# ScalarE start-up: an early wait on the first chunk's load semaphore and an engine drain ahead of the main activation loop

A Trainium2 kernel in raw Bass, reviewed for correctness before it was run.

## The reference

~~~python
import numpy as np
def setup_inputs():
    batch, seq, dim = 32, 512, 1024
    return {
        "x": np.random.randn(batch, seq, dim).astype(np.float32),
    }
def reference(x: np.ndarray) -> np.ndarray:
    relu_x = np.maximum(x, 0)
    return np.sum(relu_x, axis=-1).astype(np.float32)
import numpy as _np_drawn
_drawn = setup_inputs
def setup_inputs():
    _np_drawn.random.seed(29391719)
    return _drawn()
~~~

## The kernel before

This version passed the check below.

~~~python
import concourse.bass as bass
from concourse import mybir
P = 128
D = 1024
BIG = 16
NB = 3
REGIONS = [1, 111, 16]
CHUNKS = [[(0, 0, 1), (1, 0, 15)]] + [[(1, 16 * c + 15, 16)] for c in range(6)]
ACT_STEPS = [[16], [7, 9], [7, 9], [7, 9], [4, 5, 7], [3, 4, 5]]
DVE_STEPS = [[4, 5, 7], [7, 4, 5], [7, 4, 5], [7, 4, 5], [4, 5, 7], [3, 4, 5]]
TAIL = [8, 4, 2]
CUT = 912
HEAD = 256
def kernel_body(
    nc: bass.Bass,
    x: bass.AP,
    out: bass.AP,
):
    fp32 = mybir.dt.float32
    ALU = mybir.AluOpType
    AF = mybir.ActivationFunctionType
    X = mybir.AxisListType.X
    B, S, _ = x.shape
    J = B * S // P
    NBIG = len(CHUNKS)
    assert BIG * NBIG + sum(TAIL) + 2 == J == sum(REGIONS)
    xr = x.rearrange("b s d -> (b s) d")
    of = out.rearrange("b s -> (b s)")
    start = [sum(REGIONS[:i]) for i in range(len(REGIONS))]
    xv = [
        xr[P * s : P * (s + n), :].rearrange("(p j) d -> p j d", p=P)
        for s, n in zip(start, REGIONS)
    ]
    ov = [of[P * s : P * (s + n)].rearrange("(p j) -> p j", p=P) for s, n in zip(start, REGIONS)]
    buf = nc.alloc_sbuf_tensor("buf", [P, NB, BIG, D], fp32)
    w = D - CUT
    seam = nc.alloc_sbuf_tensor("seam", [P, 2 + w + HEAD + 2], fp32)
    res = nc.alloc_sbuf_tensor("res", [P, J], fp32)
    turned = nc.alloc_sbuf_tensor("turned", [P, 32], fp32)
    n_in = NBIG + len(TAIL) + 3
    s_in = [nc.alloc_semaphore(f"s_in{i}") for i in range(n_in)]
    s_act = nc.alloc_semaphore("s_act")
    s_dve = nc.alloc_semaphore("s_dve")
    s_fact = nc.alloc_semaphore("s_fact")
    s_fdve = nc.alloc_semaphore("s_fdve")
    s_half = nc.alloc_semaphore("s_half")
    s_seam = nc.alloc_semaphore("s_seam")
    s_last = nc.alloc_semaphore("s_last")
    s_turn = nc.alloc_semaphore("s_turn")
    s_store = nc.alloc_semaphore("s_store")
    s_out = nc.alloc_semaphore("s_out")
    sp, act, dve = nc.sync, nc.scalar, nc.vector
    NTWO = len(ACT_STEPS)
    done = [sum(map(len, DVE_STEPS[: c + 1])) for c in range(NTWO)]
    tb = NBIG % NB
    code = nc.main_func.blocks[0].instructions
    arrival = next(
        i
        for i, ins in enumerate(code)
        if ins.engine == mybir.EngineType.SP and type(ins).__name__ == "InstDrain"
    )
    for c in range(NBIG + 1):
        if c >= NB:
            sp.wait_ge(s_dve, done[c - NB])
        if c < NBIG:
            i = 0
            for g, j, n in CHUNKS[c]:
                sp.dma_start(
                    out=buf[:, c % NB, i : i + n, :], in_=xv[g][:, j : j + n, :]
                ).then_inc(s_in[c], 16)
                i += n
                if c == 0:
                    code.insert(arrival, code.pop())
                    arrival += 1
    r = 0
    tail = []
    for i, n in enumerate(TAIL):
        sp.dma_start(out=buf[:, tb, r : r + n, :], in_=xv[-1][:, r : r + n, :]).then_inc(
            s_in[NBIG + i], 16
        )
        tail.append((r, n, s_in[NBIG + i]))
        r += n
    rows = xv[-1].rearrange("p j d -> p (j d)")[:, r * D : (r + 2) * D]
    flat = buf[:, tb, r : r + 2, :].rearrange("p j d -> p (j d)")
    first, second, third = [(0, CUT), (D + D // 2, 2 * D), (D + HEAD, D + D // 2)]
    for k, (lo, hi) in enumerate((first, second, third)):
        sp.dma_start(out=flat[:, lo:hi], in_=rows[:, lo:hi]).then_inc(
            s_in[NBIG + len(TAIL) + k], 16
        )
    sp.dma_start(out=seam[:, 2 : 2 + w + HEAD], in_=rows[:, CUT : D + HEAD]).then_inc(s_seam, 16)
    sp.wait_ge(s_turn, 1)
    sp.dma_start(
        out=of[0:P].rearrange("(k q) -> k q", q=32), in_=turned[0:P:32, 0:32]
    ).then_inc(s_store, 16)
    sp.wait_ge(s_fact, 1)
    sp.wait_ge(s_fdve, 1)
    sp.wait_ge(s_in[-1], 16)
    sp.dma_start(out=ov[1][:, :], in_=res[:, start[1] : start[2]]).then_inc(s_store, 16)
    def on_act(t, acc):
        return act.activation(t, t, AF.Relu, accum_out=acc)
    def on_dve(t, acc):
        return dve.tensor_scalar(
            out=t, in0=t, scalar1=0.0, scalar2=None, op0=ALU.max, op1=ALU.add, accum_out=acc
        )
    def row(c, i):
        return buf[:, c % NB, i, :], res[:, c * BIG + i : c * BIG + i + 1]
    k = 0
    for c in range(NTWO):
        alone = BIG - sum(ACT_STEPS[c])
        act.wait_ge(s_in[c], 16 * len(CHUNKS[c]))
        r = 0
        ready = []
        for n in ACT_STEPS[c]:
            t = buf[:, c % NB, r : r + n, :]
            act.activation(t, t, AF.Relu).then_inc(s_act, 1)
            k += 1
            ready += [k] * n
            r += n
        for i in range(BIG - alone // 2, BIG):
            on_act(*row(c, i))
        if alone:
            dve.wait_ge(s_in[c], 16 * len(CHUNKS[c]))
            for i in range(BIG - alone, BIG - alone // 2):
                on_dve(*row(c, i))
        r = seen = 0
        for n in DVE_STEPS[c]:
            if ready[r + n - 1] > seen:
                seen = ready[r + n - 1]
                dve.wait_ge(s_act, seen)
            dve.tensor_reduce(
                out=res[:, c * BIG + r : c * BIG + r + n],
                in_=buf[:, c % NB, r : r + n, :],
                axis=X,
                op=ALU.add,
            ).then_inc(s_dve, 1)
            r += n
        if c == 1:
            dve.wait_ge(s_dve, done[c])
            dve.transpose(out=turned[:, :], in_=res[:, 0:32]).then_inc(s_turn, 1)
    j0 = NBIG * BIG
    for c in range(NTWO, NBIG):
        act.wait_ge(s_in[c], 16 * len(CHUNKS[c]))
        dve.wait_ge(s_in[c], 16 * len(CHUNKS[c]))
        for i in range(BIG):
            ins = (on_act if i % 2 else on_dve)(*row(c, i))
            if i >= BIG - 2:
                ins.then_inc(s_fact if i % 2 else s_fdve, 1)
    for r, n, s in tail:
        act.wait_ge(s, 16)
        dve.wait_ge(s, 16)
        for i in range(r, r + n):
            f = on_act if (i - r) % 2 else on_dve
            f(buf[:, tb, i, :], res[:, j0 + i : j0 + i + 1])
    lo, hi = first
    act.wait_ge(s_in[-3], 16)
    dve.wait_ge(s_in[-3], 16)
    on_act(flat[:, lo : CUT // 2], seam[:, 0:1]).then_inc(s_half, 1)
    on_dve(flat[:, CUT // 2 : hi], seam[:, 1:2]).then_inc(s_half, 1)
    k = 2 + w
    lo, hi = second
    act.wait_ge(s_in[-2], 16)
    on_act(flat[:, lo:hi], seam[:, k + HEAD : k + HEAD + 1]).then_inc(s_seam, 1)
    lo, hi = third
    dve.wait_ge(s_in[-1], 16)
    on_dve(flat[:, lo:hi], seam[:, k + HEAD + 1 : k + HEAD + 2]).then_inc(s_seam, 1)
    act.wait_ge(s_seam, 16 + 2)
    act.wait_ge(s_half, 2)
    on_act(seam[:, 0:k], res[:, J - 2 : J - 1]).then_inc(s_last, 1)
    dve.wait_ge(s_seam, 16 + 2)
    on_dve(seam[:, k : k + HEAD + 2], res[:, J - 1 : J]).then_inc(s_last, 1)
    sp.wait_ge(s_last, 2)
    sp.dma_start(out=ov[-1][:, :], in_=res[:, start[-1] : J]).then_inc(s_out, 16)
    sp.wait_ge(s_store, 16 * (len(REGIONS) - 1))
    sp.wait_ge(s_out, 16)
_INS = ['x']
_OUTS = [((32, 512), 'float32')]
def kernel(**inputs):
    import numpy as _np
    import concourse.bacc as _bacc
    from concourse import mybir as _mybir
    from concourse.bass_utils import run_bass_kernel_spmd as _run
    nc = _bacc.Bacc("TRN2", target_bir_lowering=False, num_devices=1)
    arrays, args = {}, []
    for name in _INS:
        a = _np.ascontiguousarray(inputs[name])
        if a.dtype.kind in "iu":
            a = a.astype(_np.int64)
        arrays[f"in_{name}_dram"] = a
        args.append(nc.dram_tensor(f"in_{name}_dram", a.shape, _mybir.dt.from_np(a.dtype), kind="ExternalInput").ap())
    for i, (shape, dtype) in enumerate(_OUTS):
        dt = _mybir.dt.from_np(_np.dtype(dtype))
        args.append(nc.dram_tensor(f"out_{i}_dram", shape, dt, kind="ExternalOutput").ap())
    kernel_body(nc, *args)
    r = _run(nc, [arrays], core_ids=[0])
    got = tuple(r.results[0][f"out_{i}_dram"] for i in range(len(_OUTS)))
    return got[0]
~~~

## The change

The kernel sums relu(x) over the last axis, streaming rows through three SBUF buffers with ScalarE doing the relu and VectorE the row sums. The first chunk is loaded by two DMAs: a one-row-per-partition piece, then fifteen rows per partition. The change makes ScalarE wait for the first small piece and drain before it enters the chunk loop, so that the engine is lined up as soon as the first data lands. The loop's own wait for the whole chunk stays as it was.

~~~diff
--- before.py
+++ after.py
@@ -103,8 +103,10 @@
             out=t, in0=t, scalar1=0.0, scalar2=None, op0=ALU.max, op1=ALU.add, accum_out=acc
         )
     def row(c, i):
         return buf[:, c % NB, i, :], res[:, c * BIG + i : c * BIG + i + 1]
+    act.wait_ge(s_in[0], 16)
+    act.drain()
     k = 0
     for c in range(NTWO):
         alone = BIG - sum(ACT_STEPS[c])
         act.wait_ge(s_in[c], 16 * len(CHUNKS[c]))
~~~

## The check

The check is the build for the chip, then a run in the instruction-level simulator with its race detector on. The run must end, and the outputs must be finite and agree with the reference within bounds. The ways it can end:

A. it passes
B. a data race: two accesses to the same memory (SBUF, PSUM or DRAM) that nothing orders, a PSUM bank conflict among them
C. a semaphore race: a wait that different increments can meet, or an increment or clear that is not ordered with a wait and can change what the wait sees
D. deadlock or hang: instructions wait on each other for ever, whether the build finds the cycle, the simulator stops, or the run times out
E. NaN or inf turns up in an output or on the way
F. wrong values: finite, but they differ from the reference by more than the check allows
G. a read of memory that was never written or still holds another tile's data, or an access out of bounds
H. the build refuses the kernel: no space, an operand or instruction that the hardware rules do not allow, or a check of the builder such as low-precision accumulation
I. the chip stops the program with an error

## The review, before the run

**The new wait.** The change adds `act.wait_ge(s_in[0], 16)` and `act.drain()`. `CHUNKS[0]` is `[(0, 0, 1), (1, 0, 15)]`, so two DMAs each carry `.then_inc(s_in[c], 16)` on `s_in[0]`, and its final value is 32. SP issues them back to back with no wait between them.

The first DMA moves 128 × 4 KiB = 512 KiB and the second 7.5 MiB. Both are in flight when ScalarE waits for 16, which is half of the total.

The Trainium skill's page on DMA says a DMA's 16 is made of per-engine increments, that completion is not FIFO per issuing engine, and that two in-flight DMAs sharing one semaphore can fill each other's count. A value of 16 may therefore be the first DMA whole, or 16 − a increments of the first plus a of the second. Even at whole-DMA granularity, either DMA alone meets the threshold. Nothing orders the second DMA's increment against this wait.

**Comparison with the other waits.** Each one in the earlier kernel has a unique set of increments behind it.
- `act.wait_ge(s_in[c], 16 * len(CHUNKS[c]))` asks for 32 when c = 0 and 16 for the single-DMA chunks, always the full total.
- The tail pieces and the `first`, `second`, `third` loads each have their own semaphore.
- `s_store` gets two DMAs, and the wait is `16 * (len(REGIONS) - 1)` = 32, the total.
- `s_seam` waits for 18 = 16 + 1 + 1, `s_half` for 2, `s_last` for 2, all totals.
- `s_act` and `s_dve` are waited on at partial values, but each has one incrementing engine that completes in order.

The new wait is the only partial wait on a semaphore with two unordered DMA producers.

**Data consequences.** None that change values. No access sits between the drain and the loop's wait for 32, so the first `act.activation(t, t, AF.Relu)` on all 16 rows is still covered by both loads. VectorE's first `tensor_reduce` still waits on `s_act`. A wrong value or a data race would need a read between the two waits, and there is none.

**Deadlock.** The semaphore reaches 32 regardless. The two loads are moved ahead of SP's first `InstDrain` and depend on nothing ScalarE does. The drain waits only for earlier ScalarE work. `arrival` is computed, and the `code.pop()` moves are finished, before the new instructions are appended, so the list surgery is unaffected.

**Buffers.** Chunk c reuses slot c % 3 after `sp.wait_ge(s_dve, done[c - NB])`. The tail in slot 1 waits for `done[4]`. Chunk 5's four solo rows are in slot 2, which is not reloaded. These are unchanged.

**Shapes and initialisation.** 16·7 + 14 + 2 = 128 = J, and the regions sum to 128. `res[:, 0:32]` is fully written before the transpose, which has its own wait. `seam` columns 0 and 1 and the last two are written before the final sums read them. These are unchanged.

**Build and numerics.** A drain is an ordinary engine instruction with no operands. The arithmetic is untouched.

**Least trusted place.** `act.wait_ge(s_in[0], 16)`. Its harmlessness to the data does not remove the ambiguity in the semaphore itself. The remaining doubt is whether the race detector treats two DMAs from one SP queue as ordered, or objects only when a later access relies on the wait. The repair would be a separate semaphore for the one-row load, or dropping the wait in favour of the existing one for 32.

Chances: A 24%, B 2%, C 69%, D 2%, E 0.5%, F 0.5%, G 0.5%, H 1%, I 0.5%.

Forecast: C.

## The result

The version failed with a semaphore race.

~~~text
SemaphoreRace: Activation (I-76) waits for semaphore $100 s_in0 >= 16, which can be met by SP (I-49) (incremented it to 16) and also by SP (I-50) (incremented it to 32): on hardware the wait may pass after either.
~~~

## The repair

A later version passed the same check. Against the failing version:

~~~diff
--- before.py
+++ after.py
@@ -39,6 +39,7 @@
     turned = nc.alloc_sbuf_tensor("turned", [P, 32], fp32)
     n_in = NBIG + len(TAIL) + 3
     s_in = [nc.alloc_semaphore(f"s_in{i}") for i in range(n_in)]
+    s_row = nc.alloc_semaphore("s_row")
     s_act = nc.alloc_semaphore("s_act")
     s_dve = nc.alloc_semaphore("s_dve")
     s_fact = nc.alloc_semaphore("s_fact")
@@ -67,7 +68,7 @@
             for g, j, n in CHUNKS[c]:
                 sp.dma_start(
                     out=buf[:, c % NB, i : i + n, :], in_=xv[g][:, j : j + n, :]
-                ).then_inc(s_in[c], 16)
+                ).then_inc(s_in[c] if i or c else s_row, 16)
                 i += n
                 if c == 0:
                     code.insert(arrival, code.pop())
@@ -104,12 +105,11 @@
         )
     def row(c, i):
         return buf[:, c % NB, i, :], res[:, c * BIG + i : c * BIG + i + 1]
-    act.wait_ge(s_in[0], 16)
-    act.drain()
+    act.wait_ge(s_row, 16)
     k = 0
     for c in range(NTWO):
         alone = BIG - sum(ACT_STEPS[c])
-        act.wait_ge(s_in[c], 16 * len(CHUNKS[c]))
+        act.wait_ge(s_in[c], 16)
         r = 0
         ready = []
         for n in ACT_STEPS[c]:
@@ -121,7 +121,7 @@
         for i in range(BIG - alone // 2, BIG):
             on_act(*row(c, i))
         if alone:
-            dve.wait_ge(s_in[c], 16 * len(CHUNKS[c]))
+            dve.wait_ge(s_in[c], 16)
             for i in range(BIG - alone, BIG - alone // 2):
                 on_dve(*row(c, i))
         r = seen = 0
@@ -141,8 +141,8 @@
             dve.transpose(out=turned[:, :], in_=res[:, 0:32]).then_inc(s_turn, 1)
     j0 = NBIG * BIG
     for c in range(NTWO, NBIG):
-        act.wait_ge(s_in[c], 16 * len(CHUNKS[c]))
-        dve.wait_ge(s_in[c], 16 * len(CHUNKS[c]))
+        act.wait_ge(s_in[c], 16)
+        dve.wait_ge(s_in[c], 16)
         for i in range(BIG):
             ins = (on_act if i % 2 else on_dve)(*row(c, i))
             if i >= BIG - 2:
~~~

## Which parts matter

Each of these was run through the same check:

- the repair without its part at lines 107 to 108 (from `act.wait_ge(s_in[0], 16)`) of the failing version: passed the check
- the repair without its part at lines 124 to 124 (from `dve.wait_ge(s_in[c], 16 * len(CHUNKS[c]))`) of the failing version: passed the check
- the repair without its part at lines 144 to 145 (from `act.wait_ge(s_in[c], 16 * len(CHUNKS[c]))`) of the failing version: passed the check
- only the part of the repair at lines 112 to 112 (from `act.wait_ge(s_in[c], 16 * len(CHUNKS[c]))`) of the failing version: read memory that it had not written, or went out of bounds ("RuntimeError: Attempt to read data for sbuf tensor buf (id: 6) accessed memory that's partially uninitialized")
- the repair without its part at lines 70 to 70 (from `).then_inc(s_in[c], 16)`) of the failing version: deadlocked ("DeadlockException: Deadlock detected! / simulate(): machine quiescent with 15 timeline(s) still parked — deadlock: /   core 0 I-104: parked on DeviceAcquire { device: Engine { engine: DVE, component: WAIT_STAGE }, role: OTHER, parts: DeviceParts { mask: 65535, mode: 0 } }")
- the repair without its part at lines 112 to 112 (from `act.wait_ge(s_in[c], 16 * len(CHUNKS[c]))`) of the failing version: deadlocked ("DeadlockException: Deadlock detected! / simulate(): machine quiescent with 27 timeline(s) still parked — deadlock: /   core 0 I-101: parked on DeviceAcquire { device: Engine { engine: Activation, component: WAIT_STAGE }, role: OTHER, parts: DeviceParts { mask: 65535, mode: 0 } }")

## Why

**The fault.** Chunk 0 is `[(0, 0, 1), (1, 0, 15)]`, so SP issues two loads for it. Both end in `.then_inc(s_in[c], 16)` with c = 0. `s_in[0]` therefore goes to 16 and then to 32, and SP puts no wait between the two loads.

The change adds `act.wait_ge(s_in[0], 16)`, whose threshold is half of that total. Either load alone supplies 16, so the value does not say which one has finished.

The message says this directly. I-49 took the semaphore to 16 and I-50 took it to 32, and the wait I-76 "may pass after either". In code order I-49 is the one-row load and I-50 the fifteen-row load. I-76 is the new line, since ScalarE's only other wait on `s_in[0]` asks for `16 * len(CHUNKS[c])` = 32. A wait for 32 needs both increments and leaves nothing open. The earlier version had only that wait on `s_in[0]`, and it passed.

**What the repair does.** `.then_inc(s_in[c] if i or c else s_row, 16)` gives the one-row load its own semaphore. `s_in[0]` then has one producer and a final value of 16. The loop's wait must fall from 32 to 16 with it.

The runs show that these two edits belong together.
- Without line 70, both loads still feed `s_in[0]` and nothing increments `s_row`. ScalarE's `act.wait_ge(s_row, 16)` stands ahead of all its relus and never passes. VectorE's first wait in chunk 0 is on `s_act`, which those relus raise, so it waits behind ScalarE. The check reports a deadlock.
- Without line 112, ScalarE passes `s_row` and then waits for 32 on a semaphore that stops at 16. This also deadlocks.
- With line 112 alone, both waits on `s_in[0]` ask for 16 while two loads feed it. ScalarE starts relu on 16 rows before they are all loaded, and the run reads uninitialised `buf`. In the failing version the wait for 32 was what protected the data.

The allocation of `s_row` is needed because line 70 names it. Leaving it out was not run.

**What does not matter to the check.** Lines 124 and 144 to 145 change no number. At line 124, `alone` is nonzero only for chunk 5, and lines 144 to 145 run only for chunk 6. Both chunks have one load, so the old expression is already 16. The runs without these parts passed.

The drain is not the cause. The repair without its part at lines 107 to 108 keeps the drain and the old wait, and it passed, because `s_in[0]` then has a single producer.

**Cure or silence.** The full repair is a cure: each of chunk 0's two loads has its own semaphore, and ScalarE waits for both loads at their full counts. The variant without lines 107 to 108 also passes, but there nothing waits on `s_row`. Row 0 of the chunk is then read on the strength of the other load's completion. That removes the message without a wait on `s_row`.

**Not settled.** Why the detector raised no data race in that variant is not shown. It may treat loads from one SP queue as ordered for data, or it may miss the case. Deleting only the new wait and keeping the drain was not run.

## On a chip

In the failing version the early wait could pass at a mixed count, since the Trainium skill's page "DMA: Bandwidth & Descriptors" says that two DMAs in flight on one semaphore can fill each other's count. By the code this would not spoil values, because only `act.drain()` stands between it and the wait for 32 that covers both loads, so here only the checker objects. No chip run of the variant that never waits on `s_row` is shown.

## The review in hindsight

The review was right. What decided it was setting the threshold against the semaphore's total: two loads make 32, the new wait asks for 16, and "either DMA alone meets the threshold". Comparing this with every other partial wait then singled out the new line. The review also kept the data question apart, noting that the loop's wait for 32 still covered the reads; the run with line 112 alone bears that out.

It left open whether the checker objects only when a later access relies on the wait. The result answers no: no read stood between this wait and the next.

There is one real flaw, in the suggested repair. "A separate semaphore for the one-row load" is incomplete as written. With that load moved away, `s_in[0]` stops at 16, so the loop's wait for 32 must be lowered too. The run without line 112 deadlocked on exactly this.

## What to carry to other kernels

When a wait is added on an existing semaphore, add up all its increments and ask which subsets reach the threshold. If several DMAs that nothing orders feed it, a threshold below their full total does not say which of them have landed, and the checker here refused such a threshold even though no read depended on it. When one producer moves to a new semaphore, change the old semaphore's thresholds and add a wait on the new one in the same edit: missing a threshold deadlocked here, while missing the new wait passed the check, though nothing then waits on `s_row`.
